# A change to a kernel

A Trainium2 kernel in raw Bass. Each change is traced through the code before it is run; then its result is given, and at the end why.

## The inputs

From the reference program:

~~~python
D_MODEL = 1024
BATCH = 1
SEQ = 512
DEPTH = 2
CHUNK = 64
Q_BLOCK = 128
N_MIXERS = 2
DIFF_HEADS = 8
DIFF_HEAD_DIM = D_MODEL // (2 * DIFF_HEADS)
SB_HEADS = 16
SB_HEAD_DIM = D_MODEL // SB_HEADS
N_GROUPS = 4
EXPERTS_PER_GROUP = 8
N_EXPERTS = N_GROUPS * EXPERTS_PER_GROUP
TOP_K = 2
EXPERT_HIDDEN = D_MODEL // 2
MOE_BLOCK = 128
RMS_EPS = 1e-6
SUBLN_EPS = 1e-5
MEM_LEN = 256
EPS = 1e-6
GLA_HEADS = 4
GLA_DV = 96
GLA_DK = 48
GLA_QK = GLA_HEADS * GLA_DK
GLA_WIDTH = GLA_HEADS * GLA_DV
GLA_GATE_RANK = 16
GLA_TAU = 16.0
GLA_CHUNK = 64
CONV_WIDTH = 256
CONV_K = 3
MLA_HEADS = 6
MLA_NOPE = 64
MLA_ROPE = 32
MLA_V = 64
MLA_Q_RANK = 256
MLA_KV_RANK = 256
MLA_WIDTH = MLA_HEADS * MLA_V
ROPE_BASE = 10000.0
D_MIX = GLA_WIDTH + CONV_WIDTH + MLA_WIDTH
MEM_HEADS = 4
MEM_HEAD_DIM = 128
MEM_INNER = MEM_HEADS * MEM_HEAD_DIM
IN_WIDTH = sum(IN_SPLITS)
_drawn_inputs = setup_inputs
def setup_inputs(seed=0):
    out = dict(first_inputs(seed))
    for name, value in second_inputs(seed + 1).items():
        if name != "x":
            out[name + "_2"] = value
    return out
def setup_inputs(seed=0):
    import zlib
    import numpy as np
    out = dict(_drawn_inputs(seed))
    spreads = {}
    factors = {'norm1_g': 3.373,
     'diff_lambda_k1': 8.0,
     'diff_lambda_q2': 8.0,
     'diff_subln_g': 3.934,
     'router_group_b': 5.185,
     'router_expert_b': 3.932,
     'gla_b_gate_2': 8.0,
     'gla_norm_2': 5.772,
     'mla_q_norm_2': 8.0,
     'mla_kv_norm_2': 8.0,
     'norm_xattn_2': 8.0,
     'norm_mem_2': 8.0,
     'norm_final_2': 2.826}
    for name, (base, spread) in spreads.items():
        noise = np.random.default_rng([zlib.crc32(name.encode()), seed]).standard_normal(out[name].shape)
        drawn = base * np.exp(spread * noise) if base else spread * noise
        out[name] = __import__('jax').numpy.asarray(drawn.astype(out[name].dtype))
    for name, factor in factors.items():
        out[name] = (out[name] * factor).astype(out[name].dtype)
    return out
~~~

## The kernel

This version passes the check below. Parts that the changes do not touch are left out, as marked.

~~~python
import math
from contextlib import ExitStack
import numpy as np
import concourse.bass as bass
from concourse import mybir
F32 = mybir.dt.float32
F32R = mybir.dt.float32r
I32 = mybir.dt.int32
ALU = mybir.AluOpType
ACT = mybir.ActivationFunctionType
AX = mybir.AxisListType.X
P = 128
D = 1024
S = 512
T = S // P
KD = D // P
DEPTH = 2
BANK = 512
# ... lines 19 to 26 left out
HD = 64
GROUPS = 4
PER_GROUP = 8
EXPERTS = GROUPS * PER_GROUP
# ... lines 31 to 37 left out
TABLE = MAX_BLOCKS + 4
MEM = 256
MT = MEM // P
GH, GDK, GDV, CHUNK = 4, 48, 96, 64
# ... lines 42 to 55 left out
UNITS = {("qkv", 0): 3 * D // BANK, ("qkv", 1): 3 * D // BANK, ("attn_out", 0): D // BANK,
         ("project", 0): len(IN_CHUNKS), ("project", 1): len(IN_CHUNKS), ("mix_out", 0): D // BANK, ("mix_out", 1): D // BANK}
def shape_constants():
    p = np.arange(P)[:, None]
    c = np.arange(P)[None, :]
    same = (p // CHUNK) == (c // CHUNK)
# ... lines 62 to 67 stand in the diff
        "ones": np.ones((P, P)),
        "gla_cum": -1.0 / 16 * (same & (p <= c)),
# ... lines 70 to 93 left out
        self.kind, self.arg, self.fill, self.load, self.turn, self.residual = kind, arg, fill, load, turn, residual
        self.scaled, self.grouped, self.tiles_before = scaled, grouped, tiles_before
# ... lines 96 to 136 left out
def gla_fill(stage, what, h, part=0):
# ... lines 138 to 157 left out
def plan_stages():
    kinds = []
    for layer in range(DEPTH):
# ... lines 161 to 167 left out
    for layer in range(DEPTH):
        kinds += [("norm", ("mix", layer)), ("project", layer), ("latent_up", layer), ("latent", layer),
                  ("gla", layer), ("conv", layer), ("mtrans", layer), ("mix_out", layer),
                  ("norm", ("xattn", layer)), ("xq", layer),
                  ("xattn", layer), ("xtrans", layer), ("x_out", layer)]
# ... lines 173 to 179 stand in the diff
    }
    readers = {
        "diff": [diff_fills()["mod", g] for g in range(1, MOD_GROUPS) for _ in range(MOD_CHUNKS)], "attn_out": [6, 7],
# ... lines 183 to 186 left out
    plan, last_reader, fill, seen, residual, updates, scaled, grouped, tiles = [], [], 0, {}, None, 0, 0, 0, 0
    for kind, arg in kinds:
# ... lines 189 to 204 left out
        if kind in ("attn_out", "mix_out", "x_out"):
            residual = ("fills", fill)
        if kind in ("combine", "final"):
# ... lines 208 to 211 left out
def build_program(nc, x, c, norm1_g, norm2_g, ada_w, ada_b, diff_w_in, diff_w_out,
# ... lines 213 to 220 left out
    plan, last_reader = plan_stages()
    ctx = ExitStack()
    with ctx:
        def sbuf(name, shape, dtype=F32):
            return ctx.enter_context(nc.sbuf_tensor(name, shape, dtype))
        def semaphore(name):
            return ctx.enter_context(nc.semaphore(name))
# ... lines 228 to 231 left out
        XN, XN_R = twofold("normed_by_token", [P, T, D])
        HT, HT_R = twofold("normed_by_feature", [P, KD, S])
# ... lines 234 to 237 left out
        SCR, SCR_R = twofold("scratch", [P, 6144])
# ... lines 239 to 246 left out
        def const(name):
            a, n = table_at[name]
            return CON[:, a:a + n]
        ident = const("ident")
        ones = const("ones")
# ... lines 252 to 262 left out
        RW = sbuf("router_weights", [P, KD, GROUPS + EXPERTS])
        RB = sbuf("router_bias", [P, GROUPS + EXPERTS])
        WTS = sbuf("expert_weights", [P, 2, T])
        TABI = sbuf("slot_table", [P, 2, TABLE], I32)
        CTRL = sbuf("block_experts", [1, MAX_BLOCKS + 8], I32)
        ROWS_IN = sbuf("block_rows_in", [P, 1], I32)
# ... lines 269 to 281 left out
        xn_d = nc.dram_tensor("xn_rows", [S, D], F32, kind="Internal").ap()
        mod_d = nc.dram_tensor("modulation", [DEPTH, 6 * D], F32, kind="Internal").ap()
        y_d = nc.dram_tensor("y_rows", [2 * S, D], F32, kind="Internal").ap()
# ... lines 285 to 292 left out
        def full_wait(eng, n):
            eng.wait_ge(bank_full[n % BANKS], n // BANKS + 1)
        def drained_wait(eng, n):
            eng.wait_ge(bank_drained[n % BANKS], n // BANKS + 1)
        def free_wait(eng, n):
            if n >= BANKS:
                eng.wait_ge(bank_drained[n % BANKS], n // BANKS)
        def loaded_wait(eng, u):
            eng.wait_ge(slot_loaded[u % SLOTS], 16 * (u // SLOTS + 1))
        def bank(n):
            return PS[:, n % BANKS, :]
        def slot(u, width, k=KD):
            return RING[:, u % SLOTS, 0:k * width].rearrange("p (k n) -> p k n", k=k)
        def residual_wait(eng, stage, t=None):
# ... lines 307 to 321 left out
        xn_ready = semaphore("xn_ready")
# ... lines 323 to 344 left out
        a_copied = semaphore("a_copied")
        o_full = semaphore("o_full")
# ... lines 347 to 352 stand in the diff
        assigned = semaphore("assigned")
        one_hots = semaphore("one_hots")
        blocks_ready = semaphore("blocks_ready")
        xn_stored = semaphore("xn_stored")
# ... lines 357 to 404 left out
        XG = SCR[:, 0:512]
# ... lines 406 to 415 left out
        xn_halves = xn_d.rearrange("s (h n) -> (s h) n", h=2)
# ... lines 417 to 485 left out
        for name, dims in (("logits", (T, 36)), ("gmax", (T,)), ("gshift", (T, 4)), ("gexp", (T, 4)), ("gsum", (T,)),
                           ("gweight", (T,)), ("gfirst", (T, 4)), ("gtop", (T,)), ("group", (T, 4)),
                           ("masked", (T, 4, 8)), ("elogits", (T, 8)), ("top1", (T,)), ("first1", (T, 8)), ("mark1", (T,)),
                           ("hot1", (T, 8)), ("rest", (T, 8)), ("top2", (T,)), ("first2", (T, 8)), ("mark2", (T,)),
                           ("hot2", (T, 8)), ("gap", (T,)), ("gapexp", (T,)), ("total", (T,)), ("share", (T,)),
                           ("assign1", (T, 32)), ("assign2", (T, 32)), ("assigned", (T, 32)), ("rank", (T, 32)),
                           ("count", (32,)), ("nblocks", (32,)), ("upto", (32,)), ("first", (32,)), ("over", (T, 32)),
# ... lines 493 to 499 stand in the diff
                v = v.rearrange("p (a b) -> p a b", a=dims[0])
# ... lines 501 to 503 left out
            at += size
# ... lines 505 to 510 stand in the diff
                return X, T, COLS[:, 1, :], COLS[:, 0, :]
            if which == "first2":
# ... lines 513 to 578 left out
        def rounded_slot(u, width):
            return RING_R[:, (u % SLOTS) * SLOT:(u % SLOTS) * SLOT + KD * width].rearrange("p (k n) -> p k n", k=KD)
# ... lines 581 to 586 stand in the diff
            def bias_row(g):
                layer, cols = mod_group(g)
# ... lines 589 to 595 left out
            def load_early(stage, units):
                for i in units:
                    width, k, src = whole_loads(stage)[i]
                    u = stage.load + 2 * i
# ... lines 600 to 607 stand in the diff
                    for q, part in quarters:
                        columns, row = MODC[:, q, :], mod_d[layer, part * D:(part + 1) * D]
# ... lines 610 to 627 left out
                if stage.kind == "attn_out":
                    if layer:
                        drained_wait(sp, plan[[p.kind for p in plan].index("route")].fill)
                    by_lane = RW.rearrange("p (h k) n -> p h k n", h=2)
                    with nc.allow_non_contiguous_dma(reason="narrow router weights"):
                        for h in range(2):
                            rows = slice(BANK * h, BANK * (h + 1))
                            sp.dma_start(by_lane[:, h, :, 0:GROUPS], router_group_w[layer][rows].rearrange("(p k) n -> p k n", p=P)).then_inc(router_in, 16)
                            sp.dma_start(by_lane[:, h, :, GROUPS:], router_expert_w[layer][rows].rearrange("(p k) n -> p k n", p=P)).then_inc(router_in, 16)
                    sp.dma_start(RB[:, 0:GROUPS], router_group_b[layer].partition_broadcast(P)).then_inc(router_in, 16)
                    sp.dma_start(RB[:, GROUPS:], router_expert_b[layer].rearrange("g e -> (g e)").partition_broadcast(P)).then_inc(router_in, 16)
# ... lines 639 to 660 left out
                for n, load in enumerate(weight_loads(stage)):
# ... lines 662 to 668 left out
                    if stage.kind == "diff" and n == 0:
                        full_wait(sp, plan[0].fill)
# ... lines 671 to 688 left out
                if stage.kind == "attn_out":
                    if layer == 0:
                        full_wait(sp, stage_of("diff", 0).fill + len(diff_fills()) - 1)
# ... lines 692 to 700 left out
                if stage.kind == "experts":
# ... lines 702 to 711 left out
                    for n in range(2 * PARTS):
                        if n < 2 * SLOTS and n % 2 == 0:
# ... lines 714 to 719 stand in the diff
                            sp.wait_ge(xn_stored, 16 * T * (layer + 1))
                        sp.dma_start(part_at(n, 4 if n % PARTS < 4 else 2), expert_parts(n // PARTS)[n % PARTS]).then_inc(s.loaded[n], 16)
# ... lines 722 to 731 left out
        def _(pe):
            def fill_done(last, n):
                last.then_inc(bank_full[n % BANKS], 1)
            pe.wait_ge(inputs_in, 16 * N_FIRST)
            for stage in plan:
# ... lines 737 to 739 left out
                def mod_bias(n, g):
                    pe.wait_ge(bias_row_in, 16 * (g + 1))
                    for m in range(MOD_CHUNKS):
                        pe.matmul(bank(n)[32 * m:32 * (m + 1), :], ones[0:1, 0:32], MOD_BIAS[:, m * BANK:(m + 1) * BANK], start=True, stop=False, skip_group_check=True)
                def mod_unit(n, i, w):
                    for k in range(2):
                        for m in range(MOD_CHUNKS):
# ... lines 747 to 752 stand in the diff
                        n = f0 + k
                        if stage.arg == ("first1", 0) and k == KD - 1:
                            pe.wait_ge(dve_prepared, 1)
                            mod_bias(plan[0].fill, 0)
# ... lines 757 to 760 left out
                        free_wait(pe, n)
                        for t in range(tiles):
                            if k == 0 and stage.arg[0] in UNSCALED:
                                residual_wait(pe, stage, t)
                            elif k == 0:
                                pe.wait_ge(xn_ready, stage.tiles_before + t + 1)
# ... lines 767 to 772 stand in the diff
                    return rounded_slot(u0 + 2 * i + 1, unit_width(stage, i)), rounded_slot(u0 + 2 * i, unit_width(stage, i))
                def chunk_ready(k):
                    pe.wait_ge(chunk_high, stage.splits_before + k + 1)
                    pe.wait_ge(chunk_low, stage.splits_before + k + 1)
                def split_fill(n, out_ap, left, right):
                    free_wait(pe, n)
# ... lines 779 to 797 left out
                if stage.kind == "xq":
                    w = slot(u0, BANK)
                    loaded_wait(pe, u0)
                    for j in range(XH):
                        n = f0 + j
                        free_wait(pe, n)
# ... lines 804 to 808 left out
                if stage.kind == "xkv":
                    turned_at = f0 - 1 - KD // 2
                    pe.wait_ge(memory_in, 48 * (layer + 1))
                    for j in range(XH):
                        n = f0 + j
                        free_wait(pe, n)
# ... lines 815 to 825 left out
                if stage.kind == "diff":
# ... lines 827 to 829 left out
                    for what, s in diff_order():
# ... lines 831 to 845 left out
                        rows = slice(i * P, (i + 1) * P)
# ... lines 847 to 859 left out
                if stage.kind == "stick":
                    for n in range(f0 - BANKS, f0):
                        drained_wait(pe, n)
                    for r in range(STICK_STEPS + STICK_AHEAD + 1):
                        if r < STICK_STEPS:
# ... lines 865 to 867 left out
                            for m in range(2):
                                rows = slice(HD * m, HD * (m + 1))
# ... lines 870 to 891 left out
                if stage.kind in ("otrans", "mtrans", "xtrans"):
# ... lines 893 to 899 left out
                    for c in range(XH if stage.kind == "xtrans" else KD):
                        n = f0 + c
                        free_wait(pe, n)
# ... lines 903 to 915 left out
                elif stage.kind in ("attn_out", "mix_out", "x_out"):
                    chunks = XH if stage.kind == "x_out" else KD
                    w = [slot(u0, D, XH)[:, :, h * BANK:(h + 1) * BANK] if stage.kind == "x_out" else slot(u0 + h, BANK) for h in range(2)]
                    for t in range(T):
                        for half in range(2):
                            n = f0 + 2 * t + half
                            free_wait(pe, n)
                            if t == 0:
                                loaded_wait(pe, u0 + (0 if stage.kind == "x_out" else half))
                            for k in range(chunks):
                                if n == f0:
                                    if stage.kind == "attn_out" and layer == 1:
                                        pe.wait_ge(o_drained, k + 1)
                                    else:
                                        drained_wait(pe, f0 - chunks + k)
# ... lines 931 to 963 stand in the diff
                        last = pe.matmul(bank(f_slots)[:, 0:TABLE], RT("places")[:, j, :], RT("blocks")[:, j, :], start=j == 0, stop=j == 2 * T - 1)
                    fill_done(last, f_slots)
                if stage.kind == "experts":
# ... lines 967 to 975 left out
                    pe.wait_ge(s.gathered, 16)
                    rows_by_feature()
                    with pe.Fori(0, n_pairs) as b:
                        for i in range(2):
# ... lines 980 to 990 left out
                            pe.wait_ge(s.gathered, 32 * b + (16 * i + 32))
# ... lines 992 to 1087 left out
                if stage.kind == "gla":
# ... lines 1089 to 1121 left out
                    def outputs(h, n):
# ... lines 1123 to 1125 left out
                        for t in range(T):
                            cols = slice(t * GDV, (t + 1) * GDV)
                            last = pe.matmul(bank(n)[:, cols], GAT(h)[:, t, :], PR[:, t, C_GV + h * GDV:C_GV + (h + 1) * GDV], start=True, stop=False, skip_group_check=True)
                            for half in range(2):
                                if 2 * t + half:
                                    rows = slice(CHUNK * half, CHUNK * (half + 1))
# ... lines 1132 to 1134 left out
                    for h in range(GH):
                        for part in range(2):
                            n = gla_fill(stage, "update", h, part)
                            free_wait(pe, n)
                            for j in range(part, 7, 2):
                                rows = slice(CHUNK * part, CHUNK * (part + 1))
# ... lines 1141 to 1168 left out
        def _(act):
            own = [0]
            def settle(instruction):
                own[0] += 1
                instruction.then_inc(act_done, 1)
                act.wait_ge(act_done, own[0])
            def drained(instruction, n):
                instruction.then_inc(bank_drained[n % BANKS], 1)
# ... lines 1177 to 1202 left out
            for stage in plan:
# ... lines 1204 to 1212 left out
                def memory_out():
                    before = [p for p in plan[:plan.index(stage)] if p.kind == "xkv"][-1]
                    for t in range(MT):
                        n = before.fill + XH + t
                        full_wait(act, n)
                        drained(act.copy(MEM_V[:, t, :], bank(n)), n)
                    for n in range(before.fill, before.fill + XH + MT):
                        drained_wait(act, n)
                    act.dma_start(memory_d[before.arg], MEM_OUT).then_inc(memory_stored, 16)
# ... lines 1222 to 1227 left out
                if stage.kind == "final" or stage.kind == "norm" and stage.arg[0] not in UNSCALED:
                    squares(stage)
                if stage.kind == "final" and layer == 0:
# ... lines 1231 to 1240 stand in the diff
                        memory_out()
                    if stage.arg == ("first1", 0):
                        act.wait_ge(dve_prepared, 2)
                    for k in range(KD):
                        n = f0 + k
                        if k % 2 == 0:
                            full_wait(act, n)
                            bias = 0.0 if shift is None else shift[:, k:k + 1]
                            drained(act.activation(HT[:, k, 0:tiles * P], bank(n)[:, 0:tiles * P], ACT.Identity, bias=bias, scale=gain[:, k:k + 1]), n)
                        if product_after(stage):
                            drained_wait(act, n)
                            act.copy(HT_HIGH[:, k, :], HT[:, k, :]).then_inc(chunk_high, 1)
                    if stage.arg[0] in UNSCALED:
                        squares(stage)
                if stage.kind == "qkv":
                    for j in range(8):
# ... lines 1257 to 1259 left out
                        drained(act.mul(QT[:, j, :], bank(f0 + j), HD ** -0.5), f0 + j)
# ... lines 1261 to 1264 left out
                    for j in range(0, 8, 2):
# ... lines 1266 to 1269 left out
                        drained(act.copy(V[:, j % T, (j // T) * BANK:(j // T + 1) * BANK], bank(n)), n)
                if stage.kind == "diff":
                    made = {what_s: f0 + n for what_s, n in diff_fills().items()}
                    steps = DIFF_HEADS * T
                    for r in range(steps + AHEAD + 1):
                        s = r - AHEAD
                        if 0 <= s < steps:
# ... lines 1277 to 1280 left out
                            drained(act.copy(AT(s)[:, 0:L], bank(n)[:, 0:L]), n)
# ... lines 1282 to 1293 left out
                if stage.kind == "stick":
                    for r in range(STICK_STEPS + STICK_AHEAD + 2):
                        if r < STICK_STEPS:
# ... lines 1297 to 1302 left out
                            act.activation(FAIL[r % 3][:, :, S - L:S], stick_scores(r), ACT.Sigmoid, scale=-1.0).then_inc(fail_ready, 1)
# ... lines 1304 to 1307 left out
                        if 0 <= s < STICK_STEPS:
# ... lines 1309 to 1312 left out
                            act.copy(A_TURNED[s % 2][:, 0:L], STICK_TURNED[:, 0:L]).then_inc(a_copied, 1)
                        s = r - STICK_AHEAD - 2
                        if s >= 0 and s % T == T - 1:
                            c = s // T
                            act.wait_ge(o_full, s + 1)
                            act.copy(HT[:, c, :], PS[:, 6 + c % 2, :]).then_inc(o_drained, 1)
                if stage.kind == "otrans":
                    for n in range(f0 - BANKS, f0):
                        drained_wait(act, n)
                    for t in range(T):
                        act.activation(HT[:, 2 * t:2 * t + 2, :].rearrange("p a n -> p (a n)"), XN[:, t, :], ACT.Square).then_inc(squares_ready, 1)
                    for i in range(2):
                        unit_high(product_after(stage), i)
                if stage.kind == "latent_up":
                    for j in range(2 * T):
# ... lines 1328 to 1332 left out
                        drained(act.copy(VM[:, t, h:h + 3, :], kv[:, :, NOPE:]), n)
                if stage.kind in ("otrans", "mtrans", "xtrans"):
                    for c in range(XH if stage.kind == "xtrans" else KD):
                        n = f0 + c
                        if c % 2 == 0:
                            full_wait(act, n)
                            scale = SUBG[:, 1:2] if stage.kind == "otrans" else 1.0
                            drained(act.activation(HT[:, c, :], bank(n), ACT.Identity, scale=scale), n)
                        if product_after(stage):
# ... lines 1342 to 1354 stand in the diff
                        drained(last, n)
                if stage.kind == "experts":
# ... lines 1357 to 1360 left out
                    with act.Fori(0, n_pairs) as b:
                        for i in range(2):
# ... lines 1363 to 1365 left out
                            act.copy(HIDT.rearrange("p j h s -> p (j h s)"), PS[:, 3, 0:2 * P]).then_inc(s.hidden_ready, 1)
                            act.wait_ge(s.used, 2 * PARTS * b + (PARTS * i + 6))
                            act.wait_ge(s.y_free, 2 * b + (i + 1))
                            act.copy(YB, PS[:, 4, :]).then_inc(s.y_out, 1)
                    act.drain().then_inc(expert_banks_over, 1)
                if stage.kind == "combine":
                    act.wait_ge(expert_banks_over, 2 * (layer + 1))
                    act.wait_ge(experts_over, layer + 1)
                    for t in range(T):
                        for j in range(2):
                            act.dma_start(Y2[j][:, t, :], y_d[j * S + t * P:j * S + (t + 1) * P, :]).then_inc(rows_back[t], 16)
# ... lines 1377 to 1379 left out
                    before = plan[plan.index(stage) - 1]
                    for j in range(XH):
                        full_wait(act, before.fill + j)
                        drained(act.copy(MEM_K[:, j, :], bank(before.fill + j)[:, 0:MEM]), before.fill + j)
# ... lines 1384 to 1488 left out
        def _(pool):
            own = [0]
            def settle(instruction):
                own[0] += 1
                instruction.then_inc(pool_done, 1)
                pool.wait_ge(pool_done, own[0])
# ... lines 1495 to 1510 left out
            for stage in plan:
# ... lines 1512 to 1524 left out
                if stage.kind == "norm" and stage.arg == ("first1", 0):
                    drained_wait(pool, plan[0].fill)
                    store_group(0)
                if stage.kind == "diff":
                    for g in range(1, MOD_GROUPS):
                        drained_wait(pool, stage.fill + diff_fills()["mod", g])
# ... lines 1531 to 1543 left out
                if stage.kind == "gla":
                    for n in range(stage.fill - BANKS, stage.fill):
                        drained_wait(pool, n)
                    pool.memset(GLT[0:32, :], 1.0).then_inc(pool_cleared, 1)
                    pool.memset(SCR[:, 3616:3616 + 2 * BANK], 0.0).then_inc(pool_cleared, 1)
                    pool.wait_ge(group_sums, 2 + stage.turn)
# ... lines 1550 to 1569 stand in the diff
                    pool.tensor_copy(TICK[:, :], TABI[:, 0, 0:1]).then_inc(s.carried, 1)
                    with pool.Fori(0, n_pairs) as b:
                        for i in range(2):
                            pool.wait_ge(s.scattered, 32 * b + (16 * i + 16))
                            pool.tensor_copy(ROWS_OUT[:, :], TABI[:, 1, bass.ds(2 * b + i, 1)]).then_inc(s.out_listed, 1)
                            pool.sem_inc(s.y_free, 1)
# ... lines 1576 to 1582 stand in the diff
                            pool.wait_ge(s.y_out, 2 * b + (i + 2))
                            pool.wait_ge(s.out_listed, 2 * b + (i + 1))
                            pool.wait_ge(s.carried, 4 * b + (2 * i + 2))
                            pool.tensor_copy(TICK[:, :], TABI[:, 0, bass.ds(2 * b + (i + 4), 1)]).then_inc(s.carried, 1)
                            pool.indirect_dma_start(out=y_halves, out_offset=bass.IndirectOffsetOnAxis(ap=ROWS_OUT[:, 0:1], axis=0), in_=YB, in_offset=None,
                                                    bounds_check=4 * S - 1, oob_is_err=False).then_inc(s.scattered, 16)
                    pool.wait_ge(s.scattered, 32 * n_pairs + 16)
                    pool.wait_ge(s.gathered, 32 * n_pairs + 32)
                    pool.wait_ge(s.carried, 4 * n_pairs + 1)
                    pool.tensor_copy(TICK[:, :], TABI[:, 0, bass.ds(n_pairs, 1)]).then_inc(experts_over, 1)
        @block.vector
        def _(dve):
            own = [0]
            def settle(instruction):
                own[0] += 1
                instruction.then_inc(dve_done, 1)
                dve.wait_ge(dve_done, own[0])
            def drained(instruction, n):
                instruction.then_inc(bank_drained[n % BANKS], 1)
# ... lines 1602 to 1607 left out
            def chunk_low_half(product, k):
                dve.wait_ge(chunk_high, product.splits_before + k + 1)
                dve.tensor_tensor(HT_LOW[:, k, :], HT[:, k, :], HT_HIGH[:, k, :].bitcast(F32), ALU.subtract).then_inc(chunk_low, 1)
# ... lines 1611 to 1615 left out
            dve.tensor_copy(CB, CCOL[:, 2, :].unsqueeze(2).to_broadcast([P, KD, 32])).then_inc(dve_prepared, 1)
            for stage in plan:
# ... lines 1618 to 1625 left out
                if stage.kind == "norm" and stage.arg == ("first2", 0):
                    dve.wait_ge(mod_columns_in, 64)
# ... lines 1628 to 1633 stand in the diff
                            dve.tensor_scalar(XN[:, t, :], src[:, t, :], RSTD[:, t:t + 1], None, ALU.mult).then_inc(xn_ready, 1)
                    product = product_after(stage)
                    if stage.arg == ("first1", 0):
                        full_wait(dve, plan[0].fill)
                        drained(dve.tensor_copy(MOD_ROW[0], bank(plan[0].fill)), plan[0].fill)
# ... lines 1639 to 1644 left out
                    for k in range(1, KD, 2):
# ... lines 1646 to 1650 left out
                        else:
                            drained(dve.tensor_scalar(dst, src_ap, gain[:, k:k + 1], shift[:, k:k + 1], ALU.mult, ALU.add), n)
# ... lines 1653 to 1747 left out
                if stage.kind in ("otrans", "mtrans", "xtrans"):
                    for c in range(1, XH if stage.kind == "xtrans" else KD, 2):
                        n = f0 + c
                        full_wait(dve, n)
                        if stage.kind == "otrans":
                            drained(dve.tensor_scalar(HT[:, c, :], bank(n), SUBG[:, 1:2], None, ALU.mult), n)
                        else:
                            drained(dve.tensor_copy(HT[:, c, :], bank(n)), n)
# ... lines 1756 to 1760 left out
                if stage.kind in ("attn_out", "mix_out", "x_out"):
                    if stage.kind == "attn_out":
                        dve.wait_ge(mod_gates_in, 32 * (layer + 1))
                    for t in range(T):
                        for half in range(2):
# ... lines 1766 to 1768 left out
                            if stage.kind == "attn_out":
                                gated_y = SCR[:, 5120 + half * BANK:5120 + (half + 1) * BANK]
                                settle(dve.tensor_tensor(gated_y, bank(n), GB[:, 0, cols], ALU.mult))
                                drained(dve.tensor_tensor(X[:, t, cols], X[:, t, cols], gated_y, ALU.add), n)
                                if (t, half) == (1, 1):
                                    dve.wait_ge(rstd_ready, stage.scaled)
                                    for m in range(MT):
                                        dve.tensor_scalar(MEMT[:, m, :], MEMT[:, m, :], RSTD[:, MEM_AT + m:MEM_AT + m + 1], None, ALU.mult).then_inc(xn_ready, 1)
                            else:
                                drained(dve.tensor_tensor(X[:, t, cols], X[:, t, cols], bank(n), ALU.add), n)
                if stage.kind == "route":
                    def over(name, n, inner=None):
                        v = RT(name).unsqueeze(2)
                        return v.to_broadcast([P, T, n])
                    def first_of(values, top, hot, mark, n):
                        rev = const("rev")[:, 0:n].unsqueeze(1).to_broadcast([P, T, n])
                        settle(dve.tensor_tensor(RT(hot[0]), values, over(top, n), ALU.is_ge))
                        settle(dve.tensor_tensor(RT(hot[0]), RT(hot[0]), rev, ALU.mult))
# ... lines 1787 to 1795 stand in the diff
                    first_of(group_logits, "gmax", ("gfirst", "group"), "gtop", GROUPS)
                    settle(dve.tensor_tensor(RT("masked"), logits[:, :, GROUPS:].rearrange("p t (g e) -> p t g e", g=GROUPS),
                                             RT("group").unsqueeze(3).to_broadcast([P, T, GROUPS, PER_GROUP]), ALU.mult))
# ... lines 1799 to 1809 left out
                    dve.tensor_tensor(RT("assigned"), RT("assign1"), RT("assign2"), ALU.add).then_inc(assigned, 1)
# ... lines 1811 to 1813 left out
                    dve.wait_ge(pair_exp, layer + 1)
                    settle(dve.tensor_scalar_add(RT("total"), RT("gapexp"), 1.0))
# ... lines 1816 to 1825 stand in the diff
                        settle(dve.tensor_scalar_add(to, to, -ROUNDER))
                    settle(dve.tensor_scalar_add(RT("nblocks"), RT("count"), -1.0))
                    whole_blocks(RT("nblocks"), RT("nblocks"))
                    settle(dve.tensor_scalar_max(RT("nblocks"), RT("nblocks"), 0.0))
                    settle(dve.tensor_tensor_scan(RT("upto"), ones[:, 0:EXPERTS], RT("nblocks"), 0.0, ALU.mult, ALU.add))
# ... lines 1831 to 1847 left out
                    last.then_inc(one_hots, 1)
                    upto, past, pairs = RT("upto")[0:1, :], RT("past")[0:1], RT("pairs")[0:1, :]
# ... lines 1850 to 1852 left out
                    settle(dve.tensor_scalar_min(RT("expert")[0:1, :], RT("expert")[0:1, :], float(EXPERTS - 1)))
                    dve.tensor_copy(CTRL[0:1, 1:1 + EXPERTS], const("iota")[0:1, 0:EXPERTS])
                    dve.tensor_copy(CTRL[0:1, 1 + EXPERTS:1 + MAX_BLOCKS], RT("expert")[0:1, :])
                    settle(dve.tensor_scalar(pairs, upto[:, EXPERTS - 1:EXPERTS], 0.5, MIN_PAIRS + 0.25, ALU.mult, ALU.add))
                    settle(dve.tensor_scalar_add(pairs, pairs, ROUNDER))
# ... lines 1858 to 1864 stand in the diff
                    drained(dve.scalar_tensor_tensor(RT("target"), raw, -1.0, RT("empty"), ALU.add, ALU.add), f_slots)
                    drained_wait(dve, f_slots)
                    settle(dve.tensor_scalar(RT("source"), RT("target"), S - 0.5, -float(S), ALU.is_gt, ALU.mult))
                    settle(dve.tensor_tensor(RT("source"), RT("source"), RT("target"), ALU.add))
                    half = const("second_half").to_broadcast([P, TABLE])
                    dve.scalar_tensor_tensor(TABI[:, 0, :], RT("source"), 2.0, half, ALU.mult, ALU.add)
                    dve.scalar_tensor_tensor(TABI[:, 1, :], RT("target"), 2.0, half, ALU.mult, ALU.add).then_inc(blocks_ready, 1)
                if stage.kind == "experts":
# ... lines 1873 to 1881 left out
                    dve.tensor_tensor(XGT, XGT, shifts_at, ALU.add).then_inc(s.rows_ready, 1)
                    with dve.Fori(0, n_pairs) as b:
                        for i in range(2):
# ... lines 1885 to 1896 left out
                            dve.tensor_tensor(XGT, XGT, shifts_at, ALU.add).then_inc(s.rows_ready, 1)
                    dve.drain().then_inc(expert_banks_over, 1)
                if stage.kind == "combine":
                    for t in range(T):
# ... lines 1901 to 1905 left out
                        dve.tensor_tensor(X[:, t, :], X[:, t, :], y1, ALU.add).then_inc(residual_written, 1)
# ... lines 1907 to 2114 left out
~~~

## The check

Each version is built for the chip and then run in the instruction-level simulator with its race detector on. The run must end, and the outputs must be finite and agree with the reference within bounds. A version can fail by a data race, a semaphore race, a deadlock, NaN or inf, wrong values, a read of memory that it has not written, or a refusal by the build. The simulator fills memory that was never written with NaN and refuses most reads of bytes that still belong to an earlier tile.

## Change 1, to the kernel above

~~~diff
--- before.py
+++ after.py
@@ -62,6 +62,7 @@
     u = np.arange(S)[None, :] - (S - P)
     parts = {
         "ident": (p == c),
+        "both_halves": ((p % HD == c[:, 0:GROUPS + EXPERTS])),
         "alibi": np.where(np.floor_divide(u, CHUNK) <= p // CHUNK, -np.abs(p - u), NEG),
         "before": (p < c),
         "room": np.zeros((P, P)),
@@ -173,7 +174,7 @@
     kinds += [("final", 1)]
     fills = {
         "mod": 1, "norm": KD, "qkv": 24, "diff": len(diff_fills()), "stick": 0, "otrans": KD,
-        "attn_out": 8, "memory": 0, "route": 3 + KD // 2, "experts": 0, "combine": 0, "final": 0,
+        "attn_out": 8, "memory": 0, "route": 4 + KD // 2, "experts": 0, "combine": 0, "final": 0,
         "project": len(project_fills()), "latent_up": 4 * T, "latent": MH * (2 + 3 * T),
         "gla": 8 + GH * 6, "conv": 2, "mtrans": KD, "mix_out": 8,
         "xq": XH, "xkv": XH + MT, "xattn": 3 * XH * T, "xtrans": XH, "x_out": 8,
@@ -347,6 +348,7 @@
         o_drained = semaphore("o_drained")
         router_in = semaphore("router_in")
         group_shift = semaphore("group_shift")
+        even_logits_out = semaphore("even_logits_out")
         group_exp = semaphore("group_exp")
         pair_diff = semaphore("pair_diff")
         pair_exp = semaphore("pair_exp")
@@ -493,7 +495,7 @@
                            ("place", (T, 32)), ("blockof", (T, 32)), ("picked", (T, 32)), ("places_of", (2, T)),
                            ("blocks_of", (2, T)), ("places", (2 * T, P)), ("blocks", (2 * T, TABLE)), ("empty", (TABLE,)),
                            ("target", (TABLE,)), ("source", (TABLE,)), ("past", (MORE_BLOCKS, 32)), ("expert", (MORE_BLOCKS,)),
-                           ("pairs", (1,))):
+                           ("pairs", (1,)), ("by_feature", (S,))):
             size = math.prod(dims)
             v = SCR[:, at:at + size]
             if len(dims) == 2:
@@ -505,6 +507,8 @@
         assert at <= 6144
         def RT(name):
             return ROUTE[name]
+        OUTS = GROUPS + EXPERTS
+        HALF_ROWS = [slice(HD * m, HD * m + OUTS) for m in range(2)]
         def gains(stage):
             which, layer = stage.arg
             if which == "first1":
@@ -581,6 +585,8 @@
         def product_after(stage, steps=1):
             after = [p for p in plan[plan.index(stage):] if p.kind != "memory"][steps]
             return after if after.units else None
+        def stage_of(kind, layer):
+            return next(stage for stage in plan if (stage.kind, stage.arg) == (kind, layer))
         block = ctx.enter_context(nc.Block())
         @block.sync
         def _(sp):
@@ -600,8 +606,6 @@
                     full_wait(sp, last_reader[u - SLOTS])
                     sp.dma_start(slot(u, width, k), src).then_inc(slot_loaded[u % SLOTS], 16)
                     loaded_early.add(u)
-            def stage_of(kind, layer):
-                return next(stage for stage in plan if (stage.kind, stage.arg) == (kind, layer))
             for stage in plan:
                 layer = stage.arg
                 def modulation_columns(layer, quarters):
@@ -714,6 +718,10 @@
                             u = next(u for u in range(stage.load - SLOTS, stage.load) if u % SLOTS == n // 2)
                             full_wait(sp, last_reader[u])
                         if n == 2 * SLOTS:
+                            normed = stage_of("norm", ("first2", layer))
+                            for t in range(T):
+                                sp.wait_ge(xn_ready, normed.tiles_before + t + 1)
+                                sp.dma_start(xn_d[t * P:(t + 1) * P, :], XN[:, t, :]).then_inc(xn_stored, 16)
                             full_wait(sp, stage_of("route", layer).fill)
                             drained_wait(sp, stage_of("route", layer).fill)
                         if n == 2 * SLOTS + 2:
@@ -747,6 +755,16 @@
                             last = pe.matmul(bank(n)[32 * m:32 * (m + 1), :], CB[:, 2 * i + k, :], w[:, k, m * BANK:(m + 1) * BANK],
                                              start=False, stop=i == MOD_CHUNKS - 1 and k == 1, skip_group_check=True)
                     return last
+                def logit_products(route, m):
+                    n = route.fill
+                    if m == 0:
+                        free_wait(pe, n)
+                        pe.wait_ge(router_in, 96 * (route.arg + 1))
+                    for k in (2 * m, 2 * m + 1):
+                        drained_wait(pe, n - KD + k)
+                    for k in (2 * m, 2 * m + 1):
+                        last = pe.matmul(bank(n)[HALF_ROWS[k % 2], :], RW[:, k, :], HT[:, k, :], start=m == 0, stop=m == KD // 2 - 1, skip_group_check=True)
+                    return last
                 if stage.kind == "norm":
                     _, tiles, _, _ = gains(stage)
                     for k in range(KD):
@@ -767,6 +785,8 @@
                             rows = X if stage.arg[0] in UNSCALED else XN
                             last = pe.transpose(bank(n)[:, t * P:(t + 1) * P], rows[:, t, lane_columns(stage, k)], ident)
                         fill_done(last, n)
+                        if stage.arg[0] == "first2" and k % 2 and k > 1:
+                            logit_products(stage_of("route", stage.arg[1]), k // 2 - 1)
                 def unit_ready(i):
                     loaded_wait(pe, u0 + 2 * i + 1)
                     pe.wait_ge(unit_low, stage.units_before + i + 1)
@@ -931,33 +951,34 @@
                                 last = pe.matmul(bank(n), HT[:, k, t * P:(t + 1) * P], w[half][:, k, :], start=k == 0, stop=k == chunks - 1)
                             fill_done(last, n)
                 if stage.kind == "route":
-                    free_wait(pe, f0)
-                    pe.wait_ge(router_in, 96 * (layer + 1))
-                    for k in range(KD):
-                        drained_wait(pe, f0 - KD + k)
+                    fill_done(logit_products(stage, KD // 2 - 1), f0)
+                    free_wait(pe, f0 + 1)
+                    pe.wait_ge(even_logits_out, layer + 1)
+                    drained_wait(pe, f0)
+                    rows = slice(0, HD + OUTS)
                     for t in range(T):
-                        for k in range(KD):
-                            last = pe.matmul(bank(f0)[:, t * 36:t * 36 + 36], HT[:, k, t * P:(t + 1) * P], RW[:, k, :], start=k == 0, stop=k == KD - 1)
-                    fill_done(last, f0)
-                    free_wait(pe, f0 + 1)
+                        last = pe.matmul(bank(f0 + 1)[:, t * OUTS:(t + 1) * OUTS], RT("by_feature")[rows, t * P:(t + 1) * P], const("both_halves")[rows, :], start=True, stop=True)
+                    fill_done(last, f0 + 1)
+                    ranks = bank(f0 + 2)[:, 0:(T + 1) * EXPERTS]
+                    free_wait(pe, f0 + 2)
                     pe.wait_ge(assigned, layer + 1)
                     a = RT("assigned")
                     for t in range(T):
-                        for j in range(t + 1):
-                            pe.matmul(bank(f0 + 1)[:, t * EXPERTS:(t + 1) * EXPERTS], const("before") if j == t else ones, a[:, j, :], start=j == 0, stop=j == t)
-                    for t in range(T):
-                        last = pe.matmul(bank(f0 + 1)[:, T * EXPERTS:(T + 1) * EXPERTS], ones, a[:, t, :], start=t == 0, stop=t == T - 1)
-                    fill_done(last, f0 + 1)
+                        later = ranks[:, (t + 1) * EXPERTS:].rearrange("p (t n) -> p t n", n=EXPERTS)
+                        pe.matmul(later, ones, a[:, t, :].unsqueeze(1).to_broadcast([P, T - t, EXPERTS]), start=t == 0, stop=t == T - 1, skip_group_check=True)
+                    pe.matmul(ranks[:, 0:EXPERTS], const("before"), a[:, 0, :], start=True, stop=True, skip_group_check=True)
+                    last = pe.matmul(ranks[:, EXPERTS:T * EXPERTS].rearrange("p (t n) -> p t n", n=EXPERTS), const("before"), a[:, 1:, :], start=False, stop=True, skip_group_check=True)
+                    fill_done(last, f0 + 2)
                     pe.wait_ge(xn_ready, stage.tiles_before - T)
                     for m in range(KD // 2):
-                        n = f0 + 2 + m
+                        n = f0 + 3 + m
                         free_wait(pe, n)
                         for k in (2 * m, 2 * m + 1):
                             for t in range(MT):
                                 at = MEM * (k % 2) + t * P
                                 last = pe.transpose(bank(n)[:, at:at + P], MEMT[:, t, k:D:KD], ident)
                         fill_done(last, n)
-                    f_slots = f0 + 2 + KD // 2
+                    f_slots = f0 + 3 + KD // 2
                     free_wait(pe, f_slots)
                     pe.wait_ge(one_hots, layer + 1)
                     for j in range(2 * T):
@@ -1231,10 +1252,6 @@
                     memory_out()
                 if stage.kind == "norm":
                     _, tiles, gain, shift = gains(stage)
-                    if stage.arg[0] == "first2":
-                        for t in range(T):
-                            act.wait_ge(xn_ready, stage.tiles_before + t + 1)
-                            act.dma_start(xn_d[t * P:(t + 1) * P, :], XN[:, t, :]).then_inc(xn_stored, 16)
                     if product_after(stage):
                         unit_high(product_after(stage), 0)
                     if stage.arg == ("first1", 1):
@@ -1342,13 +1359,16 @@
                             drained_wait(act, n)
                             act.copy(HT_HIGH[:, c, :], HT[:, c, :]).then_inc(chunk_high, 1)
                 if stage.kind == "route":
+                    full_wait(act, f0)
+                    act.wait_ge(xn_ready, stage.tiles_before)
+                    act.copy(RT("by_feature")[HALF_ROWS[0], :], bank(f0)[HALF_ROWS[0], :]).then_inc(even_logits_out, 1)
                     act.wait_ge(group_shift, layer + 1)
                     act.activation(RT("gexp"), RT("gshift"), ACT.Exp).then_inc(group_exp, 1)
                     act.wait_ge(pair_diff, layer + 1)
                     act.activation(RT("gapexp"), RT("gap"), ACT.Exp).then_inc(pair_exp, 1)
                     act.wait_ge(late_inputs_in, 16 * N_LATE)
                     for m in range(KD // 2):
-                        n = f0 + 2 + m
+                        n = f0 + 3 + m
                         full_wait(act, n)
                         for k in (2 * m, 2 * m + 1):
                             last = act.activation(MEMHT[:, k, :], bank(n)[:, MEM * (k % 2):MEM * (k % 2 + 1)], ACT.Identity, scale=GCOL[:, 8 + layer, k:k + 1])
@@ -1550,20 +1570,20 @@
                     rstd(T * GH, GDV, 1e-6, group_rstd)
                 if stage.kind == "experts":
                     s = blocks[layer]
+                    pool.wait_ge(xn_stored, 16 * T * (layer + 1))
+                    pool.wait_ge(one_hots, layer + 1)
+                    settle(pool.memset(XG, 0.0))
+                    def gather(rows=ROWS_IN[:, 0:1]):
+                        pool.indirect_dma_start(out=XG, out_offset=None, in_=xn_halves, in_offset=bass.IndirectOffsetOnAxis(ap=rows, axis=0),
+                                                bounds_check=2 * S - 1, oob_is_err=False).then_inc(s.gathered, 16)
                     pool.wait_ge(blocks_ready, layer + 1)
-                    pool.wait_ge(xn_stored, 16 * T * (layer + 1))
+                    settle(pool.tensor_copy(ROWS_IN[:, :], TABI[:, 0, 0:1]))
+                    gather()
                     n_pairs = pool.value_load(CTRL[0:1, 0:1], min_val=MIN_PAIRS, max_val=MAX_PAIRS)
-                    settle(pool.memset(XG, 0.0))
-                    def gather():
-                        pool.indirect_dma_start(out=XG, out_offset=None, in_=xn_halves, in_offset=bass.IndirectOffsetOnAxis(ap=ROWS_IN[:, 0:1], axis=0),
-                                                bounds_check=2 * S - 1, oob_is_err=False).then_inc(s.gathered, 16)
-                    pool.tensor_copy(ROWS_IN[:, :], TABI[:, 0, 0:1]).then_inc(s.in_listed, 1)
-                    pool.wait_ge(s.in_listed, 1)
-                    gather()
                     pool.wait_ge(s.gathered, 16)
                     pool.wait_ge(s.rows_turned, 1)
                     pool.tensor_copy(ROWS_IN[:, :], TABI[:, 0, 1:2]).then_inc(s.in_listed, 1)
-                    pool.wait_ge(s.in_listed, 2)
+                    pool.wait_ge(s.in_listed, 1)
                     gather()
                     pool.dma_start(TICK[:, :], TABI[:, 0, 0:1]).then_inc(s.scattered, 16)
                     pool.wait_ge(s.scattered, 16)
@@ -1576,7 +1596,7 @@
                             pool.wait_ge(s.gathered, 32 * b + (16 * i + 32))
                             pool.tensor_copy(ROWS_IN[:, :], TABI[:, 0, bass.ds(2 * b + (i + 2), 1)]).then_inc(s.in_listed, 1)
                             pool.wait_ge(s.rows_turned, 2 * b + (i + 2))
-                            pool.wait_ge(s.in_listed, 2 * b + (i + 3))
+                            pool.wait_ge(s.in_listed, 2 * b + (i + 2))
                             pool.wait_ge(s.carried, 4 * b + (2 * i + 1))
                             pool.tensor_copy(TICK[:, :], TABI[:, 1, bass.ds(2 * b + (i + 3), 1)]).then_inc(s.carried, 1)
                             gather()
@@ -1628,6 +1648,8 @@
                     settle(shift_and_gain(0, 2))
                 if stage.kind == "norm":
                     src, tiles, gain, shift = gains(stage)
+                    if stage.arg[0] == "first2":
+                        dve.memset(RT("by_feature")[32:64, :], 0.0)
                     if stage.arg[0] not in UNSCALED:
                         dve.wait_ge(rstd_ready, stage.scaled + 1)
                         for t in range(tiles):
@@ -1787,9 +1809,11 @@
                         settle(dve.reduce_max(RT(mark), RT(hot[0]), AX))
                         settle(dve.tensor_tensor(RT(hot[1]), RT(hot[0]), over(mark, n), ALU.is_equal))
                     full_wait(dve, f0)
+                    drained(dve.tensor_copy(RT("by_feature")[HALF_ROWS[1], :], bank(f0)[HALF_ROWS[1], :]), f0)
+                    full_wait(dve, f0 + 1)
                     logits = RT("logits")
-                    drained(dve.tensor_tensor(logits, bank(f0)[:, 0:T * 36].rearrange("p (t n) -> p t n", t=T), RB[:, :].unsqueeze(1).to_broadcast([P, T, 36]), ALU.add), f0)
-                    drained_wait(dve, f0)
+                    drained(dve.tensor_tensor(logits, bank(f0 + 1)[:, 0:T * 36].rearrange("p (t n) -> p t n", t=T), RB[:, :].unsqueeze(1).to_broadcast([P, T, 36]), ALU.add), f0 + 1)
+                    drained_wait(dve, f0 + 1)
                     group_logits = logits[:, :, 0:GROUPS]
                     settle(dve.reduce_max(RT("gmax"), group_logits, AX))
                     dve.tensor_tensor(RT("gshift"), group_logits, over("gmax", GROUPS), ALU.subtract).then_inc(group_shift, 1)
@@ -1816,10 +1840,10 @@
                     settle(dve.reciprocal(RT("share"), RT("total")))
                     settle(dve.tensor_tensor(WTS[:, 0, :], RT("share"), RT("gweight"), ALU.mult))
                     settle(dve.tensor_tensor(WTS[:, 1, :], WTS[:, 0, :], RT("gapexp"), ALU.mult))
-                    full_wait(dve, f0 + 1)
-                    dve.tensor_copy(RT("rank"), bank(f0 + 1)[:, 0:T * EXPERTS].rearrange("p (t n) -> p t n", t=T))
-                    drained(dve.tensor_copy(RT("count"), bank(f0 + 1)[:, T * EXPERTS:(T + 1) * EXPERTS]), f0 + 1)
-                    drained_wait(dve, f0 + 1)
+                    full_wait(dve, f0 + 2)
+                    dve.tensor_copy(RT("rank"), bank(f0 + 2)[:, 0:T * EXPERTS].rearrange("p (t n) -> p t n", t=T))
+                    drained(dve.tensor_copy(RT("count"), bank(f0 + 2)[:, T * EXPERTS:(T + 1) * EXPERTS]), f0 + 2)
+                    drained_wait(dve, f0 + 2)
                     def whole_blocks(to, rows):
                         settle(dve.tensor_scalar(to, rows, 1.0 / ROWS, (1 - ROWS) / (2.0 * ROWS), ALU.mult, ALU.add))
                         settle(dve.tensor_scalar_add(to, to, ROUNDER))
@@ -1858,7 +1882,7 @@
                     settle(dve.tensor_scalar_add(pairs, pairs, -ROUNDER))
                     dve.tensor_scalar_add(CTRL[0:1, MAX_BLOCKS + 1:MAX_BLOCKS + 2], pairs, -1.0)
                     settle(dve.tensor_copy(CTRL[0:1, 0:1], pairs))
-                    f_slots = f0 + 2 + KD // 2
+                    f_slots = f0 + 3 + KD // 2
                     full_wait(dve, f_slots)
                     raw = bank(f_slots)[:, 0:TABLE]
                     settle(dve.tensor_scalar(RT("empty"), raw, 0.0, BIG, ALU.is_equal, ALU.mult))
~~~

### Trace

**Step 1. Hunks in order.**
- `both_halves`: new [128, 36] constant.
- `fills["route"]`: 3+4 becomes 4+4.
- `even_logits_out`: new semaphore.
- `by_feature`: 512 new columns in SCR.
- `OUTS`, `HALF_ROWS`: slices 0:36 and 64:100.
- `stage_of` moves out to the enclosing scope.
- SP now stores XN to `xn_d` at `n == 2 * SLOTS`.
- `logit_products`: router matmuls into bank `route.fill`, called from norm first2.
- PE route: a merge into f0+1, ranks rebuilt in f0+2, MEMT turns in f0+3..f0+6, slots in f0+7.
- ACT loses its XN store and gains the copy of even logits; its MEMHT fills shift by one.
- Pool: the XG memset and first gather are rearranged, and `in_listed` counts drop by one.
- DVE: a memset of `by_feature[32:64]`, the odd copy, and shifted fills.

**Step 2. Constant and scratch.** `p % HD == c[:, 0:36]` broadcasts (128,1) against (1,36), a boolean like `ident`. The named ROUTE fields before `by_feature` come to about 3.9k columns, taking roughly 50 table entries and 16 extra blocks (those constants are left out). With 512 more the total is about 4.4k, and `assert at <= 6144` guards it.

**Step 3. Early logits on PE.** Calls come at k=3 (m=0), k=5 (m=1), k=7 (m=2), then m=3 in route, so all eight chunks are covered. With eight banks, `route.fill` is norm.fill+8, the same bank as norm k=0. At m=0, `free_wait(pe, n)` waits until that fill is drained, and `drained_wait(pe, n - KD + k)` covers HT chunks 0 and 1. Can PE block itself? The drains of k=0 and k=1 need only fills already issued, so it cannot.

Does start on k=1 clear the bits of k=0? Rows 0:36 lie in quadrants 0 and 1, rows 64:100 in quadrants 2 and 3. The Trainium skill's PSUM page states that the clear covers the bank times the quadrants written, so the two groups are independent. M=36 at start partition 64 is a legal column position.

**Step 4. Logits to SBUF and merge.** ACT reads bank f0 rows 0:36 and DVE rows 64:100: same bank, different quadrants, so no collision. PE then reads `by_feature[0:100]`. Who writes rows 36:64? `dve.memset(RT("by_feature")[32:64, :], 0.0)` does.

ACT overwrites rows 32:36 after `act.wait_ge(xn_ready, stage.tiles_before)`. Those increments sit on DVE instructions issued after the memset in a FIFO engine. PE waits on `even_logits_out` and `drained_wait(pe, f0)`, so all three writers are ordered before the read. The four merge matmuls each start and stop on their own 36 columns; later clears remove bits, not data. This part gives the right logits.

Fill f0 now drains before RB is read, while SP reloads RB for layer 1 after draining that fill. The layer 1 qkv loads on SP come first and their slot waits appear to follow layer 0's route, though some of those lines are left out.

**Step 5. XN store on SP.** SP waits `normed.tiles_before + t + 1` for each tile and stores, and the XN region is reloaded only after `xn_stored` reaches 16·T·(layer+1). Pool waits for the same count. The removed ACT store had no other waiter printed.

**Step 6. Ranks, loop by hand.** Let the bank's columns be blocks 0..4 of 32.
- t=0: `later` is blocks 1..4, broadcast of 4, `start=t == 0` true: overwrites, bits set.
- t=1: blocks 2..4, start false, adds.
- t=2: blocks 3..4, adds.
- t=3: block 4, adds. Block 4 is the total count, block b the sum of tiles before b.

Next is `pe.matmul(ranks[:, 0:EXPERTS], const("before"), a[:, 0, :], start=True, stop=True, ...)`. It writes only block 0, but on all four quadrants. By the skill's PSUM page the clear covers the whole 2 KiB bank containing the output, so the bits of blocks 1..4 are cleared while their data stays.

Then `pe.matmul(ranks[:, EXPERTS:T * EXPERTS]..., start=False, ...)` adds the within-tile ranks to blocks 1..3. Their bits are clear, so it overwrites. The earlier-tile sums in blocks 1..3 are lost; block 4 keeps its right count. `skip_group_check=True` silences the simulator's group check, and the skill says no hardware error is raised.

**Step 7. What the lost sums do.** DVE copies `rank` from columns 0:128. Tokens of tiles 1, 2 and 3 now carry only their rank within the tile. With 1024 assignments over 32 experts, an expert with tokens in several tiles gives rank 0 several times. Several assignments share one slot, and the `places` by `blocks` matmul sums their entries into `raw`.

So `target` is a sum of several row numbers: another row, or beyond `bounds_check=4 * S - 1` and skipped by `oob_is_err=False`. Slots that should have held the later tiles' tokens stay empty.

Consequently many rows of `y_d` receive no scatter in layer 0. `y_d` is an Internal DRAM tensor, and no printed line fills it beforehand; a correct routing writes every row. Combine loads all rows with `act.dma_start(Y2[j][:, t, :], y_d[...])`. Unwritten bytes are NaN in the simulator.

**Step 8. Pool counters.** The first listing uses `settle`, the second makes `in_listed` 1, and the loop at b=0, i=0 makes it 2, matching `2 * b + (i + 2)`. At i=1 it is 3, matching again. `settle(pool.memset(XG, 0.0))` after `one_hots` touches SCR 0:512. If the table begins at column 0 (line left out), the fields still in use (such as upto, past, target, source) lie beyond 512. This closes on the printed field order.

**Step 9. Weighing.** The ordering changes appear sound. The bank-wide clear by the `start=True` matmul on block 0 is certain on every schedule. It corrupts layer 0's ranks and leaves `y_d` rows unwritten. The forecast is NaN in the combine of layer 0. If that DRAM happened to be finite, or if the simulator reported the unwritten read itself, the result would instead be wrong values or a never-written read.

Verdict before the run: it produces NaN or inf (chance of passing: 3 in 100).

### Result

The version produced NaN or inf.

~~~text
NonfiniteError: y_rows has 116736 nan elements, 89.0625%
~~~

## Trying a fix

Steps 6 and 7 found it: the message's 116736 NaN elements, 89.0625% of a 128 by 1024 read of y_rows, are 114 rows never scattered. Block 0's matmul must not clear the bank again; t=0's start already cleared its bits, so start=False overwrites there.

~~~diff
--- before.py
+++ after.py
@@ -967,5 +967,5 @@
                         later = ranks[:, (t + 1) * EXPERTS:].rearrange("p (t n) -> p t n", n=EXPERTS)
                         pe.matmul(later, ones, a[:, t, :].unsqueeze(1).to_broadcast([P, T - t, EXPERTS]), start=t == 0, stop=t == T - 1, skip_group_check=True)
-                    pe.matmul(ranks[:, 0:EXPERTS], const("before"), a[:, 0, :], start=True, stop=True, skip_group_check=True)
+                    pe.matmul(ranks[:, 0:EXPERTS], const("before"), a[:, 0, :], start=False, stop=True, skip_group_check=True)
                     last = pe.matmul(ranks[:, EXPERTS:T * EXPERTS].rearrange("p (t n) -> p t n", n=EXPERTS), const("before"), a[:, 1:, :], start=False, stop=True, skip_group_check=True)
                     fill_done(last, f0 + 2)
~~~

One clear remains, at t=0 over all four quadrants. Block 0 is then overwritten once, blocks 1 to 3 add their within-tile ranks to the earlier tiles' sums, and block 4 keeps the count. No semaphore or space total changes. Hidden faults could still show: the router bias reload for layer 1 still waits for fill f0, the scratch memset may meet an earlier user in layer 1, and the extra fill shifts later banks. A pass is likelier than not. Chance of passing: 80 in 100.

The patched version passed the check.

The pass bears out the cause: with one flag turned, the ranks group clears its bank once, and the wider change stays, its fewer rank matmuls and early logits included. The patch cures the fault, adds no wait and gives up nothing; it was not run on a chip. The layer 1 bias reload still waits for fill `f0`, although `RB` is now read after fill `f0 + 1`.

## Why change 1 failed

The deciding rule comes from the Trainium skill's PSUM page: a matmul that opens a group clears the written-bits of its whole 2 KiB bank on the quadrants it writes, and leaves the data; a matmul without that flag overwrites where a bit is clear. Before the change each group of columns was finished before the next start, and the count came last, so no clear met an unfinished sum. By the same page a chip clears silently too, so it would misroute (not run).

The trace in hindsight. Step 6 decided it. The block arithmetic there, the `in_listed` values in step 8 and the logit calls at k=3, 5 and 7 in step 3 recount correctly.

The result settles that the rows without a scatter show up as NaN when they are read, which step 9 had left open; that this was in layer 0 is still only likely.

Steps resting on left-out lines or a guess: the table entries and extra blocks in step 2, eight banks in step 3, the `RB` reload order in step 4, the XN reload in step 5, the making of slots from ranks and the absence of an earlier fill of `y_d` in step 7, and the start column of the table in step 8. The failing run does not reach a verdict on the layer 1 reload. The patched version keeps that code and passed, so the race detector found no race there.

To carry over. When accumulation groups in one PSUM bank are reordered, list for each start the columns in that bank and its quadrants whose sums still await an adding matmul, since the start clears their bits. `skip_group_check=True` means that this has to be checked by hand.
